# A change to a kernel

A Trainium2 kernel in raw Bass. Each change is traced through the code before it is run; then its result is given, and at the end why.

## The inputs

From the reference program:

~~~python
D_MODEL = 2048
BATCH = 1
SEQ = 256
DEPTH = 1
HEAD_DIM = 128
MOBA_HEADS = D_MODEL // (2 * HEAD_DIM)
MOBA_BLOCK = 256
MOBA_TOPK = 3
MOBA_Q_CHUNK = 64
DIFF_HEADS = D_MODEL // (4 * HEAD_DIM)
DIFF_V_DIM = 2 * HEAD_DIM
DIFF_Q_BLOCK = 128
ROT_DIM = HEAD_DIM // 4
ROPE_THETA = 500000.0
D_FF = 4 * D_MODEL
PLE_DIM = 256
NORM_EPS = 1e-6
MOBA_WIDTH = MOBA_HEADS * HEAD_DIM
DIFF_QK_WIDTH = DIFF_HEADS * 2 * HEAD_DIM
DIFF_V_WIDTH = DIFF_HEADS * DIFF_V_DIM
IN_WIDTH = 3 * MOBA_WIDTH + 2 * DIFF_QK_WIDTH + DIFF_V_WIDTH + 2 * D_MODEL
F32 = jnp.float32
D_MIX = D_MODEL
MLSTM_HEADS = 4
MLSTM_HEAD_DIM = (D_MIX // 2) // MLSTM_HEADS
MLSTM_WIDTH = MLSTM_HEADS * MLSTM_HEAD_DIM
MLSTM_CHUNK = 64
FOX_HEADS = 8
FOX_HEAD_DIM = (D_MIX - MLSTM_WIDTH) // FOX_HEADS
FOX_WIDTH = FOX_HEADS * FOX_HEAD_DIM
FOX_BLOCK = 128
D_FF_2 = ((8 * D_MODEL // 3 + 255) // 256) * 256
CONV_WIDTH = 3
EPS = 1e-6
IN_TOTAL = sum(IN_SIZES)
_drawn_inputs = setup_inputs
def setup_inputs(seed=0):
    out = dict(first_inputs(seed))
    for name, value in second_inputs(seed + 1).items():
        if name != "x":
            out[name + "_2"] = value
    return out
def setup_inputs(seed=0):
    import zlib
    import numpy as np
    out = dict(_drawn_inputs(seed))
    spreads = {}
    factors = {'diff_subln_g': 3.875,
     'g_mix_post': 4.005,
     'g_mlp_pre': 4.309,
     'g_mlp_post': 5.126,
     'g_ple_pre': 8.0,
     'g_ple_post': 5.414,
     'mix_norm_g_2': 6.448,
     'mlstm_out_g_2': 47.173,
     'fox_q_g_2': 8.0,
     'fox_k_g_2': 8.0,
     'ffn_norm_g_2': 6.694,
     'conv_b_2': 8.0,
     'ple_norm_g_2': 64.0,
     'p_2': 2.802,
     'w_ple_gate_2': 4.215,
     'w_ple_proj_2': 2.804}
    for name, (base, spread) in spreads.items():
        noise = np.random.default_rng([zlib.crc32(name.encode()), seed]).standard_normal(out[name].shape)
        drawn = base * np.exp(spread * noise) if base else spread * noise
        out[name] = __import__('jax').numpy.asarray(drawn.astype(out[name].dtype))
    for name, factor in factors.items():
        out[name] = (out[name] * factor).astype(out[name].dtype)
    return out
~~~

## The kernel

This version passes the check below. Parts that the changes do not touch are left out, as marked.

~~~python
from contextlib import ExitStack
import numpy as np
import concourse.bass as bass
from concourse import mybir
F32 = mybir.dt.float32
F32R = mybir.dt.float32r
ALU = mybir.AluOpType
ACT = mybir.ActivationFunctionType
P = 128
TOK = 256
DM = 2048
KT = DM // P
COL = 256
WIDE = 512
RING = 4
# ... lines 16 to 18 left out
FF2 = 5632
# ... lines 20 to 57 left out
G0, U0, WIDE0 = {}, {}, {}
# ... lines 59 to 65 left out
class At:
    def __init__(self, name, i=0, per_g=0, per_u=0, g=0, u=0, w=0, outer_turn=0, outer_units=0, outer_cross=0):
        self.g, self.u = G0[name] + g, U0[name] + u
        self.turn = i * (per_g // RING) + outer_turn
        self.units = i * per_u + outer_units
        self.cross = self.u - WIDE0[name] - w
        self.cross_units = i * per_u + outer_cross
    def halves(self, m):
        return 2 * self.g + m + 2 * RING * self.turn
    def unit(self, u):
        return self.u + u + self.units
    def crossed(self, u):
        return self.cross + u + self.cross_units
def at_triple(name, i, w):
    return At(name, g=8 * i, u=3 * i, w=w)
class Chain:
    def __init__(self, sem):
        self.sem, self.n, self.dyn = sem, 0, 0
# ... lines 84 to 88 left out
def loop(eng, chain, count, steps, body, start=0):
    first, outer = chain.n, chain.dyn
# ... lines 91 to 112 left out
def two_blocks(nc, a, out):
# ... lines 114 to 116 left out
    def sem(name):
        return ctx.enter_context(nc.semaphore(name))
# ... lines 119 to 121 left out
    X1 = sb("X1", [P, KT, 2, TOK], F32R)
    X2 = sb("X2", [P, KT, 2, TOK], F32R)
    G = sb("G", [P, KT, TOK])
    E = sb("E", [P, KT, TOK])
# ... lines 126 to 143 left out
    G_tok, E_tok = (b[:, :, :].rearrange("p k t -> p (k t)").rearrange("p (q d) -> p q d", q=2) for b in (G, E))
    t_tok = t[:, :, :, :].rearrange("p a b c -> p (a b c)").rearrange("p (q c) -> p q c", q=2)
    t_flat, cross_flat = (b[:, :, :, :].rearrange("p a b c -> p (a b c)") for b in (t, cross))
    cross_tok = cross_flat.rearrange("p (q c) -> p q c", q=2)
    G_flat = G[:, :, :].rearrange("p k t -> p (k t)")
    a_moved, g_moved = G_flat[:, 0:1024], G_flat[:, 1024:2048]
    conv, gelu = (G_flat[:, c:c + 1024].rearrange("p (k t) -> p k t", k=4) for c in (2048, 3072))
    def by_blocks(row):
        return row.rearrange("p (t b i) -> p b t i", t=4, b=4)
    def by_features(moved):
        return moved.rearrange("p (g t j) -> p t g j", g=8, t=4)
    def in_groups(tiles):
        return tiles.rearrange("p t (g j) -> p t g j", g=8)
# ... lines 157 to 172 left out
    G_MAX, G_DECAY = G[:, 0:4, :], G[:, 8:16, :]
    def const(name, rows=P):
# ... lines 175 to 189 left out
    def vec(name, k):
        c = col[name]
        return cols[:, bass.ds(c + k, 1)]
    raw_landed = [sem(f"raw_landed{k}") for k in range(RING)]
    const_landed, cols_landed, p_landed = (sem(n) for n in ("const_landed", "cols_landed", "p_landed"))
    first_half_landed, h_landed = [sem(f"first_half_landed{k}") for k in range(2)], sem("h_landed")
    x_landed = [sem(f"x_landed{c}") for c in range(4)]
    squares, x_squared = sem("squares"), sem("x_squared")
    x_sum_ready, col_turned = sem("x_sum_ready"), sem("col_turned")
    gain_row_landed, gain_used = [sem(f"gain_row_landed{k}") for k in range(2)], sem("gain_used")
    diag_ready, row_done, row_ready = sem("diag_ready"), sem("row_done"), sem("row_ready")
    gate_w_landed = sem("gate_w_landed")
    pair_used = sem("pair_used")
    hi_done, lo_done, half_used = sem("hi_done"), sem("lo_done"), sem("half_used")
    cross_done, evac_done = sem("cross_done"), sem("evac_done")
    x_turned, eps_ready, zeros_ready = sem("x_turned"), sem("eps_ready"), sem("zeros_ready")
    p_hi, p_ready = sem("p_hi"), sem("p_ready")
    lam_parts, lam_summed, lam_exps = (sem(n) for n in ("lam_parts", "lam_summed", "lam_exps"))
    sums_done, root_done, norm_done = sem("sums_done"), sem("root_done"), sem("norm_done")
    tile_made, tile_summed, tile_sums, tile_root, tile_norm, tile_h = (
        sem(n) for n in ("tile_made", "tile_summed", "tile_sums", "tile_root", "tile_norm", "tile_h"))
    h_ready = sem("h_ready")
    x1_hi, x1_ready = sem("x1_hi"), sem("x1_ready")
    rope_done = sem("rope_done")
    scores_done, logits_done, exp_done, probs_ready = (sem(n) for n in ("scores_done", "logits_done", "exp_done", "probs_ready"))
    probs_turned, pt_ready, pv_done = sem("probs_turned"), sem("pt_ready"), sem("pv_done")
    o_scaled, o_squares, o_turned, o_root, o_gated, o_hi, o_ready = (sem(n) for n in ("o_scaled", "o_squares", "o_turned", "o_root", "o_gated", "o_hi", "o_ready"))
    sig_done, gated, ple_gated, out_ready = (sem(n) for n in ("sig_done", "gated", "ple_gated", "out_ready"))
    conv_done, hid_done, hid_hi, hid_ready = (sem(n) for n in ("conv_done", "hid_done", "hid_hi", "hid_ready"))
    max_rows_left, decay_rows_left = (sem(n) for n in ("max_rows_left", "decay_rows_left"))
    max_rows_landed, decay_rows_landed = (sem(n) for n in ("max_rows_landed", "decay_rows_landed"))
    gates, gate_split_hi, gate_split_lo = sem("gates"), sem("gate_split_hi"), sem("gate_split_lo")
    wt_arg, wt_done, pt_gated, den_ready = (sem(n) for n in ("wt_arg", "wt_done", "pt_gated", "den_ready"))
    qk_squares, qk_root, qk_normed, qk_turned, q_ready, k_ready = (
# ... lines 224 to 229 stand in the diff
    def plan(units):
        rows = []
        for u, (form, op, k0, counts) in enumerate(units):
            for q, n in enumerate(counts):
                rows.append((u, form, op, k0 + sum(counts[:q]), n, q == 0, q == len(counts) - 1))
        return rows
# ... lines 236 to 242 left out
    GATE_BY_ROWS = [(m // 2 % 2, "wide", X1, 4 * (m // 4) + 2 * (m % 2), 2, m in (0, 2), m in (13, 15)) for m in range(16)]
    OUT2 = DOWN = plan([wide2, wide2])
    DOWN3 = [(m // 4 % 2, "wide", X2, 2 * (m % 4), 2, m % 4 == 0, False) for m in range(8)]
    DOWN3 += [(m // 2, "wide", X2, 8 + 2 * (m % 2), 2, False, m % 2 == 1) for m in range(4)]
    DOWN3 += [(u + 2, *rest) for u, *rest in plan(2 * [("wide", X2, 0, 6 * (2,))])]
    DOWN3_ENDS = (9, 11, 17, 23)
# ... lines 249 to 269 stand in the diff
    block = ctx.enter_context(nc.Block())
    @block.sync
    def _(sp):
        def load(at, g, source):
            k = at.g + g
            if not (isinstance(at.turn, int) and k + RING * at.turn < RING):
                sp.wait_ge(lo_done, at.halves(2 * g) - 2 * RING + 2)
            tiles = source.shape[0] // P
            dst = raw[:, k % RING, :, :].rearrange("p k c -> p (k c)")[:, 0:tiles * source.shape[1]]
            sp.dma_start(dst.rearrange("p (k c) -> p k c", k=tiles),
                         source.rearrange("(k p) c -> p k c", p=P)).then_inc(raw_landed[k % RING], 16)
        def wide(at, g, w, col0, row0=0, rows=2048):
            for q in range(rows // 512):
                load(at, g + q, w[bass.ds(row0 + q * 512, 512), bass.ds(col0, WIDE)])
        def unit(at, g, w, col0, row0=0, rows=2048):
# ... lines 285 to 293 left out
        def x_chunk(c):
            sp.dma_start(G[:, 4 * c:4 * c + 4, :], a["x_t"][:, c * 1024:c * 1024 + 1024].rearrange("p (k t) -> p k t", k=4)).then_inc(x_landed[c], 16)
# ... lines 296 to 298 left out
        sp.dma_start(cols[:, :], a["columns"]).then_inc(cols_landed, 16)
# ... lines 300 to 310 left out
        sp.dma_start(con[:, :], a["constants"]).then_inc(const_landed, 16)
        wide(s, 4, w_in, 2048)
        sp.dma_start(h[:, :, :], a["x"][0].rearrange("(a p) d -> p a d", p=P)).then_inc(h_landed, 16)
        for i in range(1, 4):
            heads("moba", i, 0, 1024, 2048, 6144)
        for i in range(4):
            heads("diff", i, 3072, 4096, 5120, 6144 + 1024)
# ... lines 318 to 324 stand in the diff
                s = At(name, i, 8, 2)
                for u in range(2):
                    wide(s, 4 * u, w, i * (2 * WIDE) + u * WIDE)
            loop(sp, Chain(None), 2, 0, body)
        def proj(name, w):
# ... lines 330 to 333 left out
        def wide_and_move(at, w, col0, row0, n, dst):
            wide(at, 0, w, col0, row0, 512)
            if n is not None:
                move_blocks(sp, n, dst, (0, 1), moved_by_sp)
            wide(at, 1, w, col0, row0 + 512, 1536)
# ... lines 339 to 345 stand in the diff
                    wide_and_move(s, a["w_down"][0], (u - 4) * WIDE, b * 2048, n, t_flat)
        loop(sp, Chain(None), 4, 0, ffn1)
        w = a["w_ple_gate"][0]
        for c in range(4):
            for u in range(2):
                load(At("gate1"), 2 * c + u, w[c * 512:c * 512 + 512, u * WIDE:u * WIDE + WIDE])
# ... lines 352 to 357 left out
                unit(s, 2 * u, w_in2, c + i * COL)
        loop(sp, Chain(None), 4, 0, mlstm)
        def fox(i):
            s = At("fox", i, 12, 6)
            for q in range(2):
# ... lines 363 to 377 stand in the diff
                for n in range(4):
                    wide_and_move(At(name, g=8 * pairs + 4 * n, u=2 * pairs + n, **outer), w, n * WIDE, col0, last + n if n < 2 else None, dst(n))
            else:
                s = At(name, g=8 * pairs, u=2 * pairs)
                wide(s, 0, w, 0, col0, 512)
                move_blocks(sp, last, dst(0), (0, 1), moved_by_sp)
                wide(s, 1, w, 0, col0 + 512, 512)
                wide(s, 2, w, WIDE, col0, 1024)
# ... lines 386 to 397 stand in the diff
        for n in range(7):
            leave(n + 1, n % 2, n // 2 * 512, n // 2 * 512 + 512)
        leave(8, 1, 1536, 1792)
        leave(9, 1, 1792, 2048)
        sp.wait_ge(out_landed, 16 * 9)
    @block.gpsimd
    def _(pool):
        steps = Chain(pool_steps)
        def gain_row(j, gain):
            pool.dma_start(gain_rows[:, j % 2, :], a[gain][0][(j % 4) * WIDE:(j % 4) * WIDE + WIDE].partition_broadcast(P)).then_inc(gain_row_landed[j % 2], 16)
        pool.wait_ge(rope_done, 1)
        for j in range(2):
# ... lines 410 to 415 stand in the diff
            pool.dma_start(gate_w[:, :, c0:c0 + n], w_in2[:, src:src + n].rearrange("(k p) c -> p k c", p=P)).then_inc(gate_w_landed, 16)
        gb = a["mlstm_gate_bias_2"][0]
        for r0, n, src in ((0, 4, gb[4:8]), (4, 8, a["fox_f_bias_2"][0]), (12, 4, gb[0:4])):
            pool.dma_start(small[r0:r0 + n, 40:41], src.rearrange("(k c) -> k c", c=1)).then_inc(gate_w_landed, 16)
# ... lines 420 to 427 stand in the diff
            pool.wait_ge(gain_used, j - 5)
            gain_row(j, "g_mlp_post" if j < 8 else "g_ple_post")
        for u in range(4):
            pool.wait_ge(evac_done, U0["proj2"] + u + 1)
            pool.dma_start(ple_kept[:, u * WIDE:u * WIDE + WIDE].rearrange("(q p) c -> p q c", p=P), E_tok[:, :, u * WIDE:u * WIDE + WIDE]).then_inc(ple_left, 16)
        pool.wait_ge(gates, 12)
        pool.dma_start(gate_rows[8:16, :], GR[4:12, 4]).then_inc(decay_rows_left, 16)
        pool.wait_ge(gates, 21)
        pool.dma_start(gate_rows[0:4, :], pads[0][:, P:384]).then_inc(max_rows_left, 16)
        pool.wait_ge(max_rows_left, 16)
        pool.dma_start(G_MAX, gate_rows[0:4, :].partition_broadcast(P)).then_inc(max_rows_landed, 16)
# ... lines 439 to 449 stand in the diff
        A = nc.scalar.activation
        def hi(at, m):
            k = 2 * at.g + m + LEAD
            if isinstance(at.turn, int) and k + 8 * at.turn in (0, 2):
                act.wait_ge(first_half_landed[k // 2], 16)
            else:
                act.wait_ge(raw_landed[(k // 2) % RING], 16 * (k // 2 // RING + 1) + 16 * at.turn)
            if not (isinstance(at.turn, int) and k + 8 * at.turn < RING):
                act.wait_ge(half_used, k - RING + 1 + 8 * at.turn)
            A(split[:, k % RING, :, 0, :], raw[:, (k // 2) % RING, HALF * (k % 2):HALF * (k % 2) + HALF, :], ACT.Copy).then_inc(hi_done, 1)
        def evac(at, m, u):
            s = (at.u + u) % 2
            act.wait_ge(half_used, at.halves(m) + 1)
            A(cross[:, s], ps[:, 2 * s:2 * s + 2, TOK:512], ACT.Copy).then_inc(cross_done, 1)
        def each_half(at, rows, after, final=False, split_made=None, begun=0):
            for m, (u, form, _, _, _, _, last) in enumerate(rows):
                if m >= begun and not (final and m + LEAD >= len(rows)):
                    hi(at, m)
                if split_made:
                    split_made(m)
                if last and form != "wide":
                    evac(at, m, u)
                after(m)
        def gained_hi_tile(q):
            for pair in range(2):
                act.wait_ge(x_turned, TURNED3 + 2 * q + pair + 1)
                for kt in (2 * pair, 2 * pair + 1):
                    ins = A(X1[:, kt, 0, q * P:q * P + P], pw[:, 2 * q + pair, kt % 2 * P:kt % 2 * P + P], ACT.Copy, scale=vec("g_ple_pre", kt))
                ins.then_inc(x1_hi, 1)
        def root(k):
            act.wait_ge(sums_done, k + 1)
            A(norm_root[:, k, :], norm_ms[:, k, :], ACT.Sqrt, bias=eps_col, scale=1.0 / DM).then_inc(root_done, 1)
        def row(r, bank, dst):
            act.wait_ge(row_done, r)
            A(dst, pw[:, bank, 0:TOK], ACT.Copy).then_inc(row_ready, 1)
        def square(k, c, tokens, tiles=(0, 1)):
            for q in tiles:
                if squared(k) or c or q:
                    act.wait_ge(squares, squared(k) + 2 * c + q)
                A(junk[:, :], tokens(q), ACT.Square, accum_out=norm_sq[:, k, q, c:c + 1]).then_inc(squares, 1)
        def square_h(k, c):
            square(k, c, lambda q: h[:, q, columns(c)])
        def gained_hi(e, c, gain):
            for pair in range(2):
                act.wait_ge(x_turned, turned(e) + 2 * c + pair + 1)
                for k in range(2):
# ... lines 496 to 501 stand in the diff
        for c in range(4):
            act.wait_ge(x_landed[c], 16)
            for kt in range(4 * c, 4 * c + 4):
                ins = A(X1[:, kt, 0, :], G[:, kt, :], ACT.Copy, scale=vec("g_mix_pre", kt))
                if kt % 2:
                    ins.then_inc(x1_hi, 1)
            if c < LEAD:
                hi(At("moba"), c - LEAD)
        def set_up_steps(m):
# ... lines 511 to 513 left out
            if m == 5:
                act.wait_ge(sums_done, 1)
                A(rn[:, 0, :], pw[:, 0, 0:TOK], ACT.Sqrt, bias=eps_col, scale=1.0 / DM).then_inc(root_done, 1)
# ... lines 517 to 526 left out
        def copy_pt(k, heads, turned_probs=PT):
            for hh in range(heads):
                act.wait_ge(probs_turned, k + hh + 1)
                A(turned_probs[:, hh, :], pw[:, hh, 0:384], ACT.Copy).then_inc(pt_ready, 1)
# ... lines 531 to 534 left out
        def o_square(values, scale=(1.0, 1.0)):
# ... lines 536 to 600 left out
        def branch(n):
            s = at_triple("branch", n, 3 * n)
            def after(m):
# ... lines 604 to 608 left out
                    o_norm(3)
                if n == 0 and m == 8:
                    diff_hi(3)
                if m == 7:
                    if n:
# ... lines 614 to 624 stand in the diff
                kt = 4 * c + 2 * pair
                A(X1[:, kt:kt + 2, 0, :], pw[:, 2 * (c % 2) + pair, :].rearrange("p (k t) -> p k t", k=2), ACT.Copy).then_inc(x1_hi, 1)
        for n in range(4):
            branch(n)
        def plain(name, rows, g=0, u=0, per=(4, 2), **outer):
# ... lines 630 to 632 left out
        def embed(k, operand):
            act.wait_ge(p_landed, 16 * (k + 1))
            A(operand[:, :, 0, :], emb[k], ACT.Copy).then_inc(p_hi, 1)
        def out1(i):
            s = At("out1", i, 8, 2)
            def after(m):
# ... lines 639 to 641 left out
                if m % 8 == 7:
                    u = m // 8
                    act.wait_ge(half_used, s.halves(m) + 1)
# ... lines 645 to 649 left out
        def proj_unit(at, u, g0, banks=None):
            if u % 2 == 0:
                act.wait_ge(pair_used, g0 + u // 2 + 1)
            else:
                act.wait_ge(half_used, at.halves(u) + 1)
            act.wait_ge(evac_done, at.unit(u))
            s = (at.u + u) % 2
            A(E_tok[:, :, columns(u)], ps[:, 2 * s:2 * s + 2, :] if banks is None else banks, ACT.Copy).then_inc(evac_done, 1)
# ... lines 658 to 669 left out
        def keep_tokens(s, m, u, k, func):
            act.wait_ge(half_used, s.halves(m) + 1)
# ... lines 672 to 678 left out
        def hidden_hi(k, tiles):
            for pair in range(2):
                p0 = 2 * pair
                A(in_groups(X2[:, 4 * k + p0:4 * k + p0 + 2, 0, :]), tiles[:, p0:p0 + 2], ACT.Copy).then_inc(hid_hi, 1)
        def ffn1(b):
# ... lines 684 to 690 stand in the diff
                def after(m):
                    if first and i == 0:
                        if m == 0:
                            square_h(2, 0)
                            gained_hi(2, 3, "g_mlp_pre")
# ... lines 696 to 927 left out
        fox(0)
        fox(1)
        def out2(i):
            s = At("out2", i, 8, 2)
# ... lines 932 to 941 stand in the diff
        act.wait_ge(evac_done, U0["out2"] + 4)
        square_h(7, 3)
        def ffn2(name, b, pairs, c0):
            outer = dict(outer_turn=b * 12, outer_units=b * 12)
            def finish(i):
                act.wait_ge(hid_done, c0 + i + 1)
                hidden_hi(i, in_groups(conv))
            def up(i):
                s = At(name, i, 8, 2, **outer)
                c = c0 + i
                def after(m):
                    if c == 0:
                        if m == 0:
                            gained_hi(5, 3, "ffn_norm_g_2")
# ... lines 956 to 961 stand in the diff
                        keep_tokens(s, m, m // 8, 7, ACT.Copy)
                    if m == 12:
                        wait_for_move(act, FFN2_MOVES + 2 * c)
                        A(in_groups(a_pad[:, :, 2:TOK + 2]), by_features(a_moved), ACT.Copy).then_inc(padded, 1)
                    if m == 14:
                        act.wait_ge(conv_done, c + 1)
                        for j in range(4):
                            ins = A(gelu[:, j, :], conv[:, j, :], ACT.Gelu, bias=vec("conv_b_2", 4 * c + j))
                        ins.then_inc(sig_done, 1)
                each_half(s, UP, after)
            def down(i):
                each_half(At(name, i, 8, 2, g=8 * pairs, u=2 * pairs, **outer), DOWN, lambda m: finish(pairs - 1) if i == 0 and m == 4 else None)
            def last_down(s):
# ... lines 975 to 984 stand in the diff
            if name == "ffn2":
                down(0)
                down(1)
            else:
                last_down(At(name, g=8 * pairs, u=2 * pairs))
# ... lines 990 to 992 left out
        def last_gate(s):
# ... lines 994 to 997 left out
            A(t_tok[:, 0, :], ps[:, bank, :], ACT.Sigmoid, scale=norm_col[:, 8, 0:1]).then_inc(sig_done, 1)
            act.wait_ge(half_used, s.halves(15) + 1)
            A(t_tok[:, 1, 0:TOK], ps[:, bank + 1, 0:TOK], ACT.Sigmoid, scale=norm_col[:, 8, 1:2]).then_inc(sig_done, 1)
            A(t_tok[:, 1, TOK:512], ps[:, bank + 1, TOK:512], ACT.Sigmoid, scale=norm_col[:, 8, 1:2]).then_inc(sig_done, 1)
        def gate2(i):
            s = At("gate2", i, 8, 2)
            def after(m):
                if i == 0 and m == 1:
                    act.wait_ge(evac_done, U0["ffn2b"] + 10)
# ... lines 1007 to 1023 left out
    def _(dve):
        steps = Chain(dve_steps)
        TT, STT = nc.vector.tensor_tensor, nc.vector.scalar_tensor_tensor
        def settled():
            dve.wait_ge(dve_steps, steps.done())
        def lo(at, m):
            k = 2 * at.g + m + LEAD
            dve.wait_ge(hi_done, k + 1 + 8 * at.turn)
            TT(split[:, k % RING, :, 1, :], raw[:, (k // 2) % RING, HALF * (k % 2):HALF * (k % 2) + HALF, :],
               split[:, k % RING, :, 0, :], ALU.subtract).then_inc(lo_done, 1)
        def evac(at, u, dst):
            s = (at.u + u) % 2
            dve.wait_ge(cross_done, at.crossed(u) + 1)
            TT(dst, ps[:, 2 * s:2 * s + 2, 0:TOK], cross[:, s], ALU.add).then_inc(evac_done, 1)
        def evac_normed(at, u, dst, norm):
# ... lines 1039 to 1042 left out
            TT(dst, dst, over(norm, 2), ALU.mult).then_inc(evac_done, 1)
        def evac_tokens(at, u, k, dst):
# ... lines 1045 to 1049 left out
            nc.vector.tensor_scalar(dst[:, 1, :], dst[:, 1, :], norm_col[:, k, 1:2], None, ALU.mult).then_inc(evac_done, 1)
        def evac_values(at, u, k):
            evac_tokens(at, u, k, V)
        def gained_lo(e, c, gain):
            for pair in range(2):
                dve.wait_ge(x1_hi, made(e) + 2 * c + pair + 1)
                for k in range(2):
# ... lines 1057 to 1062 stand in the diff
            for kt in (2 * pair, 2 * pair + 1):
                ins = STT(X1[:, kt, 1, ts], pw[:, 2 * q + pair, kt % 2 * P:kt % 2 * P + P], vec("g_ple_pre", kt), X1[:, kt, 0, ts], ALU.mult, ALU.subtract)
            ins.then_inc(x1_ready, 1)
        def wide_sums(at, m, u):
            dve.wait_ge(half_used, at.halves(m) + 1)
            s = (at.u + u) % 2
            return ps[:, 2 * s:2 * s + 2, :]
        def evaced(at, u):
            dve.wait_ge(evac_done, at.unit(u) + 1)
        def each_half(at, rows, after, final=False, begun=0):
            for m in range(len(rows)):
                if m >= begun and not (final and m + LEAD >= len(rows)):
                    lo(at, m)
                after(m)
# ... lines 1077 to 1091 left out
        def add_normed_tile(c, q, done):
            STT(h[:, q, columns(c)], G_tok[:, q, columns(c)], norm_col[:, 3, q:q + 1], h[:, q, columns(c)], ALU.mult, ALU.add).then_inc(done, 1)
# ... lines 1094 to 1156 left out
        def logits(scores, k, tables, scale, probs=PR):
# ... lines 1158 to 1177 left out
        def o_scale(n, values, dst, more=None):
# ... lines 1179 to 1259 left out
        def branch(n):
            s = at_triple("branch", n, 3 * n)
            cs = columns(n)
            def after(m):
# ... lines 1264 to 1270 left out
                    diff_lo(3)
                if m == 11:
                    dve.wait_ge(evac_done, s.unit(1))
                    TT(G_tok[:, :, cs], G_tok[:, :, cs], wide_sums(s, 11, 1), ALU.mult).then_inc(evac_done, 1)
                if m == 15:
# ... lines 1276 to 1287 stand in the diff
                kt = 4 * c + 2 * pair
                TT(X1[:, kt:kt + 2, 1, :], pw[:, 2 * (c % 2) + pair, :].rearrange("p (k t) -> p k t", k=2), X1[:, kt:kt + 2, 0, :],
                   ALU.subtract).then_inc(x1_ready, 1)
        for n in range(4):
            branch(n)
        def embed(k, operand):
            dve.wait_ge(p_hi, k + 1)
            TT(operand[:, :, 1, :], emb[k], operand[:, :, 0, :], ALU.subtract).then_inc(p_ready, 1)
        def out1(i):
            s = At("out1", i, 8, 2)
            def after(m):
# ... lines 1299 to 1301 left out
                if m % 8 == 7:
# ... lines 1303 to 1308 left out
                    TT(G_tok[:, :, columns(n)], wide_sums(s, m, m // 8), row, ALU.mult).then_inc(evac_done, 1)
# ... lines 1310 to 1313 left out
        dve.wait_ge(evac_done, U0["out1"] + 4)
# ... lines 1315 to 1332 left out
        def hidden_lo(k, n, tiles):
            for pair in range(2):
                dve.wait_ge(hid_hi, n + pair + 1)
                p0 = 2 * pair
                hi_part, lo_part = (in_groups(X2[:, 4 * k + p0:4 * k + p0 + 2, part, :]) for part in range(2))
                TT(lo_part, tiles[:, p0:p0 + 2], hi_part, ALU.subtract).then_inc(hid_ready, 1)
        def ffn1(b):
            first = isinstance(b, int) and b == 0
            last = isinstance(b, int) and b == 3
            outer = dict(outer_turn=b * 8, outer_units=b * 8)
# ... lines 1343 to 1361 left out
            def down(i):
                s = At("ffn1", i, 8, 2, g=16, u=4, **outer)
                def after(m):
# ... lines 1365 to 1369 left out
                    if m % 8 == 7:
                        u = m // 8
                        dst = G_tok[:, :, columns(2 * i + u)]
# ... lines 1373 to 1474 left out
        def gate_steps(m):
# ... lines 1476 to 1495 left out
            if m == 8:
# ... lines 1497 to 1501 left out
                for k in range(8):
                    src, dst, back = pads[k % 2], pads[1 - k % 2], 1 << k
# ... lines 1504 to 1564 left out
        def fox(i):
# ... lines 1566 to 1579 left out
            def decay(q):
                for hh in range(2):
                    rows = G_DECAY[:, 2 * q + hh, :]
# ... lines 1583 to 1622 left out
        def add_h(at, m, u, n):
            cs = columns(n)
            dve.wait_ge(evac_done, at.unit(u))
            TT(h[:, :, cs], h[:, :, cs], wide_sums(at, m, u), ALU.add).then_inc(evac_done, 1)
        def out2(i):
            s = At("out2", i, 8, 2)
# ... lines 1629 to 1638 stand in the diff
        steps.step(nc.vector.memset(a_pad[:, :, 0:2], 0.0))
        def ffn2(name, b, pairs, c0):
            outer = dict(outer_turn=b * 12, outer_units=b * 12)
            def gate_hidden(i):
                c = c0 + i
                wait_for_move(dve, FFN2_MOVES + 2 * c + 1)
                dve.wait_ge(sig_done, 4 + c + 1)
                TT(in_groups(conv), by_features(g_moved), in_groups(gelu), ALU.mult).then_inc(hid_done, 1)
# ... lines 1647 to 1685 left out
            def down(i):
                s = At(name, i, 8, 2, g=8 * pairs, u=2 * pairs, **outer)
                def after(m):
                    if i == 0:
                        finish_last(m)
                    if m % 8 == 7:
                        add_h(s, m, m // 8, 2 * i + m // 8)
                each_half(s, DOWN, after)
# ... lines 1694 to 1704 stand in the diff
            if name == "ffn2":
                down(0)
                down(1)
            else:
                last_down(At(name, g=8 * pairs, u=2 * pairs))
# ... lines 1710 to 1712 left out
        def gated_tile(sig, q, c0, c1):
# ... lines 1714 to 1717 left out
            TT(h[:, q, cs], h[:, q, cs], t_tok[:, q, c0:c1], ALU.add).then_inc(out_ready, 1)
        def gate2(i):
# ... lines 1720 to 1747 left out
    def _(pe):
# ... lines 1749 to 1769 left out
        def wide_tile(banks, x, w, start, stop, tokens):
            for q in tokens:
                dst = banks[:, q, :].rearrange("p (a c) -> p a c", a=2)
# ... lines 1773 to 1777 left out
        def each_half(at, rows, ready=None, before=None, start=0, amid=None):
            for m, (u, form, op, k0, per, first, last) in list(enumerate(rows))[start:]:
                if before:
                    before(m)
                if first:
                    unit_start(at, u)
                if ready:
                    ready(m, u, k0 + per)
                pe.wait_ge(lo_done, at.halves(m) + 1)
                if amid and m >= 14:
                    blocks(at, m, u, form, op, 0, range(k0, k0 + 2), first, False)
                    amid(m)
                    blocks(at, m, u, form, op, 2, range(k0 + 2, k0 + per), False, last).then_inc(half_used, 1)
                else:
                    blocks(at, m, u, form, op, 0, range(k0, k0 + per), first, last).then_inc(half_used, 1)
        def by_tiles(at, rows, m0, before, amid=None):
# ... lines 1794 to 1819 left out
        def turn(e, c, rows=h):
            if c >= 2:
                pe.wait_ge(x1_ready, made(e) + 2 * c - 2)
            for pair in range(2):
                for k in range(2):
                    kt = 4 * c + 2 * pair + k
                    for q in range(2):
                        ins = T(pw[:, 2 * (c % 2) + pair, k * TOK + q * P:k * TOK + q * P + P], rows[:, q, kt * P:kt * P + P], ident)
                ins.then_inc(x_turned, 1)
# ... lines 1829 to 1922 left out
        def weigh_diff(j):
            pe.wait_ge(evac_done, U0["diff"] + 3 * (j - j % 2) + 3)
# ... lines 1925 to 1929 left out
        def branch(n):
            def before(m):
                if n == 0 and m == 3:
                    turn_o(2, 0, O1)
                    weigh_diff(3)
                if n == 0 and m == 8:
                    pe.wait_ge(o_ready, 11)
# ... lines 1937 to 1949 stand in the diff
        def last_mix(m):
            if m == 3:
                pe.wait_ge(gated, 4)
                turn(1, 3, G_tok)
# ... lines 1954 to 1958 left out
        def proj_unit(at, u, op, tile, banks=None):
# ... lines 1960 to 1962 left out
            if u % 2 == 0:
                pe.wait_ge(lo_done, at.halves(2 * g) + 2)
            first = blocks(at, 2 * g, u, "wide", op, u % 2, (tile,), True, False, banks=banks)
            last = blocks(at, 2 * g + 1, u, "wide", op, u % 2, (tile + 1,), False, True, banks=banks)
            if u % 2 == 0:
                last.then_inc(pair_used, 1)
            else:
                first.then_inc(half_used, 1)
                last.then_inc(half_used, 1)
# ... lines 1972 to 1978 left out
        pe.wait_ge(evac_done, U0["proj1"] + 2)
        turn_normed(2, 0, 1)
        def ffn1(b):
            outer = dict(outer_turn=b * 8, outer_units=b * 8)
# ... lines 1983 to 1985 left out
            def hidden(m, u, upto):
# ... lines 1987 to 2012 left out
        def last_turns(m):
            if m in (5, 8):
                turn_normed(3, 1, 2 + m // 8)
        at = At("gate1")
        by_tiles(at, GATE_BY_ROWS, 0, gate1_before, gate1_amid)
        each_half(at, GATE_BY_ROWS, x1_is(3), last_turns, start=4)
# ... lines 2019 to 2115 left out
        fox(1)
        def out2(i):
            s = At("out2", i, 8, 2)
            def before(m):
                if i == 0:
# ... lines 2121 to 2130 stand in the diff
        def ffn2(name, b, pairs, c0):
            outer = dict(outer_turn=b * 12, outer_units=b * 12)
            def start_up(m):
                if m == 1:
                    pe.wait_ge(evac_done, U0["out2"] + 4)
                    turn(5, 3)
            def hidden(m, u, upto):
                if u == 0:
                    pe.wait_ge(hid_ready, 32 + 2 * c0 + upto // 2)
            for i in range(pairs):
                each_half(At(name, i, 8, 2, **outer), UP, x1_is(5), start_up if c0 + i == 0 else None)
            if name == "ffn2":
# ... lines 2143 to 2154 stand in the diff
        def gate2_turn(m):
            if m == 2:
                pe.wait_ge(evac_done, U0["ffn2b"] + 10)
                turn(6, 3)
        each_half(At("gate2"), GATE, x1_is(6), gate2_turn)
# ... lines 2160 to 2179 left out
~~~

## The check

Each version is built for the chip and then run in the instruction-level simulator with its race detector on. The run must end, and the outputs must be finite and agree with the reference within bounds. A version can fail by a data race, a semaphore race, a deadlock, NaN or inf, wrong values, a read of memory that it has not written, or a refusal by the build. The simulator fills memory that was never written with NaN and refuses most reads of bytes that still belong to an earlier tile. The race detector takes semaphore waits and drains, with what follows from them, as order. Queue order serves between TensorE's matmuls and transposes, except in the row-tile case below; on another engine it does not order a compute instruction's write after an earlier compute instruction's read, whatever the distance. It also counts as data races, when nothing orders them, two engines on one PSUM bank and 32-partition quadrant, reads included; two matmuls from different row tiles of one tiling mode into one bank and quadrant; and two Pool instructions in which different Q7 cores both read or both write the same 16 partitions, the cores being counted from each operand's start partition. A wait on an engine's compute instruction covers its earlier compute instructions. Most reads of SBUF or PSUM bytes last written under another tensor's name are refused, padding included.

## Change 1, to the kernel above

~~~diff
--- before.py
+++ after.py
@@ -224,6 +224,7 @@
         sem(n) for n in ("qk_squares", "qk_root", "qk_normed", "qk_turned", "q_ready", "k_ready"))
     tokens_kept, blocks_made, padded = (sem(n) for n in ("tokens_kept", "blocks_made", "padded"))
     moved_by_sp, moved_by_pool = sem("moved_by_sp"), sem("moved_by_pool")
+    second_by_sp, second_by_pool = sem("second_by_sp"), sem("second_by_pool")
     out_landed = sem("out_landed")
     ple_left, ple_back = sem("ple_left"), sem("ple_back")
     act_steps, dve_steps, pool_steps = sem("act_steps"), sem("dve_steps"), sem("pool_steps")
@@ -249,21 +250,25 @@
     FOX = plan(2 * [tokens1, tokens1, tokens1])
     def columns(n):
         return slice(n * WIDE, n * WIDE + WIDE) if isinstance(n, int) else bass.ds(n * WIDE, WIDE)
-    SHIFT = {e: 2 * (e > 2) for e in range(7)}
+    TURNED = {1: -6, 2: 2, 3: 12, 4: 20, 5: 22, 6: 24}
     def turned(e):
-        return 8 * (e - 1) + SHIFT[e]
+        return TURNED[e]
     def made(e):
-        return 8 * e + SHIFT[e]
-    TURNED3, MADE3 = 16, 24
+        return 8 * e + 2 * (e > 2)
+    TURNED3, MADE3 = 10, 24
     def squared(k):
         return 8 * (k - 1)
-    FFN2_MOVES = 16
-    def move_blocks(queue, n, dst, quadrants, moved):
+    MIX_MOVES, FFN1_MOVES, OUT2_MOVES, FFN2_MOVES, DOWN3_MOVES = 0, 3, 19, 22, 44
+    MIX_MOVED = [E[:, 4 * c:4 * c + 4, :].rearrange("p k t -> p (k t)") for c in range(3)]
+    DOWN3_ROUTES = [(cross_flat, t_flat), (a_moved, g_moved), (cross_flat, t_flat)]
+    DOWN3_BY_SP = [moved_by_sp, second_by_sp, moved_by_sp]
+    DOWN3_BY_POOL = [moved_by_pool, second_by_pool, moved_by_pool]
+    def move_blocks(queue, n, dst, quadrants, moved, src=cross_flat):
         queue.wait_ge(blocks_made, n + 1)
         for a in quadrants:
             for b in range(4):
-                src = cross_flat[32 * a:32 * a + 32].rearrange("p (q b c) -> p q b c", q=2, b=4)[:, :, b, :]
-                queue.dma_start(dst[32 * b:32 * b + 32].rearrange("p (q a c) -> p q a c", q=2, a=4)[:, :, a, :], src).then_inc(moved, 16)
+                rows = src[32 * a:32 * a + 32].rearrange("p (q b c) -> p q b c", q=2, b=4)[:, :, b, :]
+                queue.dma_start(dst[32 * b:32 * b + 32].rearrange("p (q a c) -> p q a c", q=2, a=4)[:, :, a, :], rows).then_inc(moved, 16)
     def wait_for_move(eng, n):
         eng.wait_ge(moved_by_sp, 128 * (n + 1))
         eng.wait_ge(moved_by_pool, 128 * (n + 1))
@@ -318,7 +323,10 @@
         for n in range(4):
             s = at_triple("branch", n, 3 * n)
             wide(s, 0, w_in, 8192 + n * WIDE)
-            wide(s, 4, a["w_br_moba"][0], n * WIDE, rows=1024)
+            wide(s, 4, a["w_br_moba"][0], n * WIDE, rows=512)
+            if n:
+                move_blocks(sp, MIX_MOVES + n - 1, MIX_MOVED[n - 1], (0, 1), moved_by_sp)
+            wide(s, 5, a["w_br_moba"][0], n * WIDE, 512, 512)
             wide(s, 6, a["w_br_diff"][0], n * WIDE, rows=1024)
         def square(name, w):
             def body(i):
@@ -339,7 +347,7 @@
         def ffn1(b):
             for u in range(8):
                 s = At("ffn1", g=4 * u, u=u, outer_turn=b * 8, outer_units=b * 8)
-                n = b * 4 + (u - 2) if 2 <= u < 6 else None
+                n = FFN1_MOVES + b * 4 + (u - 2) if 2 <= u < 6 else None
                 if u < 4:
                     wide_and_move(s, a["w_up"][0], b * 2048 + u * WIDE, 0, n, t_flat)
                 else:
@@ -363,15 +371,16 @@
                 for u, c in enumerate((4104, 5128, 6152)):
                     unit(s, 6 * q + 2 * u, w_in2, c + q * COL + i * (2 * COL))
         loop(sp, Chain(None), 2, 0, fox)
-        square("out2", a["w_out_2"][0])
+        for u in range(4):
+            wide_and_move(At("out2", g=4 * u, u=u), a["w_out_2"][0], u * WIDE, 0, OUT2_MOVES + u - 2 if u > 1 else None, t_flat)
         def ffn2(name, b, pairs, c0):
             outer = dict(outer_turn=b * 12, outer_units=b * 12)
             col0 = c0 * WIDE
             def dst(u):
                 return g_moved if u % 2 else a_moved
             for u in range(2 * pairs):
-                n = FFN2_MOVES + 2 * c0 + u - 2 if u > 1 else None
-                wide_and_move(At(name, g=4 * u, u=u, **outer), a["w_up_2"][0], u % 2 * FF2 + col0 + u // 2 * WIDE, 0, n, dst(u))
+                n = FFN2_MOVES + 2 * c0 + u - 2 if u > 1 else OUT2_MOVES + 2 if c0 + u == 0 else None
+                wide_and_move(At(name, g=4 * u, u=u, **outer), a["w_up_2"][0], u % 2 * FF2 + col0 + u // 2 * WIDE, 0, n, t_flat if c0 + u == 0 else dst(u))
             last = FFN2_MOVES + 2 * c0 + 2 * pairs - 2
             w = a["w_down_2"][0]
             if name == "ffn2":
@@ -386,12 +395,21 @@
                 wide(s, 4, w, 0, col0 + 1024, 512)
                 move_blocks(sp, last + 1, dst(1), (0, 1), moved_by_sp)
                 wide(s, 5, w, WIDE, col0 + 1024, 512)
-                for n in range(2, 4):
-                    wide(s, 3 * n, w, n * WIDE, col0, 1536)
+                wide(s, 6, w, 2 * WIDE, col0, 1536)
+                wide(s, 9, w, 3 * WIDE, col0, 512)
+                for n in range(2):
+                    src, moved_to = DOWN3_ROUTES[n]
+                    move_blocks(sp, DOWN3_MOVES + n, moved_to, (0, 1), DOWN3_BY_SP[n], src)
+                    wide(s, 10 + n, w, 3 * WIDE, col0 + 512 + 512 * n, 512)
         ffn2("ffn2", 0, 4, 0)
         ffn2("ffn2", 1, 4, 4)
         ffn2("ffn2b", 0, 3, 8)
-        square("gate2", a["w_ple_gate_2"][0])
+        w = a["w_ple_gate_2"][0]
+        wide(At("gate2"), 0, w, 0, 0, 1024)
+        move_blocks(sp, DOWN3_MOVES + 2, t_flat, (0, 1), moved_by_sp)
+        wide(At("gate2"), 2, w, 0, 1024, 1024)
+        for u in range(1, 4):
+            wide(At("gate2", g=4 * u, u=u), 0, w, u * WIDE)
         def leave(ready, q, c0, c1):
             sp.wait_ge(out_ready, ready)
             sp.dma_start(out[0, q * P:q * P + P, c0:c1], h[:, q, c0:c1]).then_inc(out_landed, 16)
@@ -410,6 +428,8 @@
             gain_row(j, "g_mix_post")
         pool.wait_ge(o_ready, 12)
         pool.dma_start(emb[0], a["p_t"][:, :].rearrange("p (k t) -> p k t", k=2)).then_inc(p_landed, 16)
+        for n in range(3):
+            move_blocks(pool, MIX_MOVES + n, MIX_MOVED[n], (2, 3), moved_by_pool)
         pool.wait_ge(gated, 4)
         w_in2 = a["w_in_2"][0]
         for c0, n, src in ((0, 4, 4100), (4, 8, 7176), (12, 4, 4096)):
@@ -420,8 +440,8 @@
         for j in range(2, 6):
             pool.wait_ge(evac_done, U0["out1"] + j - 1)
             gain_row(j, "g_mix_post" if j < 4 else "g_mlp_post")
-        for n in range(FFN2_MOVES):
-            move_blocks(pool, n, t_flat, (2, 3), moved_by_pool)
+        for n in range(16):
+            move_blocks(pool, FFN1_MOVES + n, t_flat, (2, 3), moved_by_pool)
         pool.wait_ge(hid_ready, 32)
         pool.dma_start(emb[1], a["p_2_t"][:, :].rearrange("p (k t) -> p k t", k=2)).then_inc(p_landed, 16)
         for j in range(6, 12):
@@ -439,11 +459,16 @@
         pool.wait_ge(decay_rows_left, 16)
         pool.dma_start(G_DECAY, gate_rows[8:16, :].partition_broadcast(P)).then_inc(decay_rows_landed, 16)
         pool.wait_ge(ple_left, 16 * 4)
+        for n in range(3):
+            move_blocks(pool, OUT2_MOVES + n, t_flat, (2, 3), moved_by_pool)
         for n in range(FFT2 // 2):
             move_blocks(pool, FFN2_MOVES + n, g_moved if n % 2 else a_moved, (2, 3), moved_by_pool)
         pool.wait_ge(hid_ready, 32 + FFT2 // 2)
         for q in range(2):
             pool.dma_start(E_tok[:, q, :], ple_kept[q * P:q * P + P, :]).then_inc(ple_back, 16)
+        for n in range(3):
+            src, moved_to = DOWN3_ROUTES[n]
+            move_blocks(pool, DOWN3_MOVES + n, moved_to, (2, 3), DOWN3_BY_POOL[n], src)
     @block.scalar
     def _(act):
         steps = Chain(act_steps)
@@ -496,6 +521,12 @@
                     kt = 4 * c + 2 * pair + k
                     ins = A(X1[:, kt, 0, :], pw[:, 2 * (c % 2) + pair, k * TOK:k * TOK + TOK], ACT.Copy, scale=vec(gain, kt))
                 ins.then_inc(x1_hi, 1)
+        def gained_hi_moved(c, gain, moved_to):
+            for k in range(4):
+                kt = 4 * c + k
+                ins = A(X1[:, kt, 0, :].rearrange("p (g j) -> p g j", g=8), by_features(moved_to)[:, k], ACT.Copy, scale=vec(gain, kt))
+                if k % 2:
+                    ins.then_inc(x1_hi, 1)
         act.wait_ge(eps_ready, 1)
         A(small[:, 62:63], eps_col, ACT.Sqrt)
         act.wait_ge(cols_landed, 16)
@@ -614,11 +645,17 @@
                         act.wait_ge(gated, n)
                     token_unit(s, 7, 0, ACT.Sigmoid, lambda q: t_tok[:, q, :])
                 if n == 3 and m == 9:
-                    mix_hi(0)
-                    mix_hi(1)
-                if n == 3 and m == 13:
-                    mix_hi(2)
+                    act.wait_ge(half_used, s.halves(7) + 1)
+                    mix_hi_moved(0)
+                    mix_hi_moved(1)
+                if n == 3 and m == 12:
+                    mix_hi_moved(2)
             each_half(s, BRANCH, after)
+        def mix_hi_moved(c):
+            wait_for_move(act, MIX_MOVES + c)
+            for pair in range(2):
+                kt = 4 * c + 2 * pair
+                A(in_groups(X1[:, kt:kt + 2, 0, :]), by_features(MIX_MOVED[c])[:, 2 * pair:2 * pair + 2], ACT.Copy).then_inc(x1_hi, 1)
         def mix_hi(c):
             for pair in range(2):
                 act.wait_ge(x_turned, turned(1) + 2 * c + pair + 1)
@@ -684,7 +721,7 @@
             first = isinstance(b, int) and b == 0
             outer = dict(outer_turn=b * 8, outer_units=b * 8)
             def finish(k):
-                wait_for_move(act, b * 4 + k)
+                wait_for_move(act, FFN1_MOVES + b * 4 + k)
                 hidden_hi(k, by_features(t_flat))
             def up(i):
                 s = At("ffn1", i, 8, 2, **outer)
@@ -932,10 +969,12 @@
             def after(m):
                 if i == 0:
                     finish_fox(1, m)
-                if m % 8 == 3 and (i or m > 7):
+                if m % 8 == 4 and (i or m > 7):
                     n = 2 * i + m // 8 - 1
+                    act.wait_ge(evac_done, U0["out2"] + n + 1)
                     square_h(7, n)
-                    gained_hi(5, n, "ffn_norm_g_2")
+                    wait_for_move(act, OUT2_MOVES + n)
+                    gained_hi_moved(n, "ffn_norm_g_2", t_flat)
             each_half(s, OUT2, after)
         out2(0)
         out2(1)
@@ -956,6 +995,7 @@
                             root(7)
                         if m == 7:
                             act.wait_ge(norm_done, 8)
+                            act.wait_ge(x1_ready, made(5) + 6)
                     if m == 4 and i:
                         finish(i - 1)
                     if m % 8 == 7:
@@ -975,10 +1015,16 @@
                 def after(m):
                     if m == 4:
                         finish(pairs - 1)
-                    if m in (13, 15, 21):
-                        n = (13, 15, 21).index(m)
+                    if m in (14, 16, 22):
+                        n = (14, 16, 22).index(m)
+                        act.wait_ge(evac_done, U0["ffn2b"] + 6 + n + 1)
                         square_h(8, n)
-                        gained_hi(6, n, "ple_norm_g_2")
+                        if n == 1:
+                            act.wait_ge(second_by_sp, 128)
+                            act.wait_ge(second_by_pool, 128)
+                        else:
+                            wait_for_move(act, DOWN3_MOVES + n // 2)
+                        gained_hi_moved(n, "ple_norm_g_2", DOWN3_ROUTES[n][1])
                 each_half(s, DOWN3, after)
             for i in range(pairs):
                 up(i)
@@ -1057,6 +1103,18 @@
                     kt = 4 * c + 2 * pair + k
                     ins = STT(X1[:, kt, 1, :], pw[:, 2 * (c % 2) + pair, k * TOK:k * TOK + TOK], vec(gain, kt), X1[:, kt, 0, :], ALU.mult, ALU.subtract)
                 ins.then_inc(x1_ready, 1)
+        def gained_lo_moved(e, c, gain, moved_to):
+            for pair in range(2):
+                dve.wait_ge(x1_hi, made(e) + 2 * c + pair + 1)
+                for k in (2 * pair, 2 * pair + 1):
+                    kt = 4 * c + k
+                    hi_part, lo_part = (X1[:, kt, part, :].rearrange("p (g j) -> p g j", g=8) for part in range(2))
+                    ins = STT(lo_part, by_features(moved_to)[:, k], vec(gain, kt), hi_part, ALU.mult, ALU.subtract)
+                ins.then_inc(x1_ready, 1)
+        def turn_rows(rows, c, src=cross_flat):
+            for q in range(2):
+                ins = nc.vector.transpose(src[:, q * WIDE:q * WIDE + WIDE], by_blocks(rows[:, q, columns(c)]))
+            ins.then_inc(blocks_made, 1)
         def gained_lo_pair(q, pair):
             dve.wait_ge(x1_hi, MADE3 + 2 * q + pair + 1)
             ts = slice(q * P, q * P + P)
@@ -1276,12 +1334,23 @@
                     TT(t_tok, t_tok, wide_sums(s, 15, 2), ALU.mult).then_inc(evac_done, 1)
                     evaced(s, 2)
                     TT(G_tok[:, :, cs], G_tok[:, :, cs], t_tok, ALU.add).then_inc(gated, 1)
+                    if n < 3:
+                        dve.wait_ge(gated, n + 1)
+                        if n:
+                            wait_for_move(dve, MIX_MOVES + n - 1)
+                        turn_rows(G_tok, n)
                 if n == 3 and m == 9:
-                    mix_lo(0)
-                    mix_lo(1)
-                if n == 3 and m == 13:
-                    mix_lo(2)
+                    mix_lo_moved(0)
+                    mix_lo_moved(1)
+                if n == 3 and m == 12:
+                    mix_lo_moved(2)
             each_half(s, BRANCH, after)
+        def mix_lo_moved(c):
+            for pair in range(2):
+                dve.wait_ge(x1_hi, made(1) + 2 * c + pair + 1)
+                kt = 4 * c + 2 * pair
+                hi_part, lo_part = (in_groups(X1[:, kt:kt + 2, part, :]) for part in range(2))
+                TT(lo_part, by_features(MIX_MOVED[c])[:, 2 * pair:2 * pair + 2], hi_part, ALU.subtract).then_inc(x1_ready, 1)
         def mix_lo(c):
             for pair in range(2):
                 dve.wait_ge(x1_hi, made(1) + 2 * c + pair + 1)
@@ -1629,10 +1698,14 @@
             def after(m):
                 if i == 0 and m == 2:
                     finish_fox(1)
-                if m % 8 == 4 and (i or m > 7):
-                    gained_lo(5, 2 * i + m // 8 - 1, "ffn_norm_g_2")
+                if m % 8 == 5 and (i or m > 7):
+                    gained_lo_moved(5, 2 * i + m // 8 - 1, "ffn_norm_g_2", t_flat)
                 if m % 8 == 7:
-                    add_h(s, m, m // 8, 2 * i + m // 8)
+                    n = 2 * i + m // 8
+                    add_h(s, m, m // 8, n)
+                    if n < 3:
+                        evaced(s, m // 8)
+                        turn_rows(h, n)
             each_half(s, OUT2, after)
         out2(0)
         out2(1)
@@ -1694,11 +1767,15 @@
             def last_down(s):
                 def after(m):
                     finish_last(m)
-                    if m in (14, 16, 22):
-                        gained_lo(6, (14, 16, 22).index(m), "ple_norm_g_2")
+                    if m in (15, 17, 23):
+                        n = (15, 17, 23).index(m)
+                        gained_lo_moved(6, n, "ple_norm_g_2", DOWN3_ROUTES[n][1])
                     if m in DOWN3_ENDS:
                         n = DOWN3_ENDS.index(m)
                         add_h(s, m, n, n)
+                        if n < 3:
+                            evaced(s, n)
+                            turn_rows(h, n, DOWN3_ROUTES[n][0])
                 each_half(s, DOWN3, after)
             for i in range(pairs):
                 up(i)
@@ -1937,13 +2014,6 @@
                     turn_o(3, 0, O1)
                 if n == 0 and m == 12:
                     pe.wait_ge(o_ready, 12)
-                if n == 3 and m == 9:
-                    pe.wait_ge(gated, 2)
-                    turn(1, 0, G_tok)
-                    turn(1, 1, G_tok)
-                if n == 3 and m == 13:
-                    pe.wait_ge(gated, 3)
-                    turn(1, 2, G_tok)
             each_half(at_triple("branch", n, 3 * n), BRANCH, None, before)
         for n in range(4):
             branch(n)
@@ -2121,10 +2191,6 @@
                     finish_fox(s, 1, m)
                     if m == 7:
                         pe.wait_ge(o_ready, 24)
-                if m % 8 == 2 and (i or m > 7):
-                    u = 2 * i + m // 8 - 1
-                    pe.wait_ge(evac_done, U0["out2"] + u + 1)
-                    turn(5, u)
             each_half(s, OUT2, None, before)
         out2(0)
         out2(1)
@@ -2143,12 +2209,7 @@
                 for i in range(2):
                     each_half(At(name, i, 8, 2, g=8 * pairs, u=2 * pairs, **outer), DOWN, hidden)
             else:
-                each_half(At(name, g=8 * pairs, u=2 * pairs), DOWN3, hidden, last_turns)
-        def last_turns(m):
-            if m in (12, 14, 20):
-                u = (12, 14, 20).index(m)
-                pe.wait_ge(evac_done, U0["ffn2b"] + 6 + u + 1)
-                turn(6, u)
+                each_half(At(name, g=8 * pairs, u=2 * pairs), DOWN3, hidden)
         ffn2("ffn2", 0, 4, 0)
         ffn2("ffn2", 1, 4, 4)
         ffn2("ffn2b", 0, 3, 8)
~~~

### Trace

1. The hunks, in order.
 - New semaphores `second_by_sp` and `second_by_pool`.
 - A `TURNED` table replaces the formula. Move numbers become MIX 0, FFN1 3, OUT2 19, FFN2 22, DOWN3 44. New buffers are `MIX_MOVED` in E and `DOWN3_ROUTES`, and `move_blocks` gets `src`.
 - SP: moves between the branch loads, renumbered ffn1, unrolled out2, the ffn2 unit 0 move, DOWN3 moves, gate2 split around a move.
 - Pool: the same moves for quadrants 2 and 3.
 - ACT: `gained_hi_moved`, `mix_hi_moved`, later slots, a wait on `x1_ready`.
 - DVE: `gained_lo_moved`, `mix_lo_moved`, `turn_rows`.
 - PE: turns 0 to 2 of e = 1, 5 and 6 removed.

2. Does `x_turned` still count right? Each turn adds 2. For e=1 only c=3 remains: the waits are -6+6+1=1 and 2. e=2 runs from 2 to 10, and `TURNED3`=10. The old e=3 span was 16 to 26, ten increments, so e=4 starts at 20 and ends at 28. e=5, c=3 waits for 22+6+1=29 and 30. e=6, c=3 waits for 31 and 32. The table agrees. `x1_hi` and `x1_ready` still get two per c, so `made` holds.

3. Do the move numbers cover one another? MIX has 3, FFN1 16 (3 to 18), OUT2 3 (19 to 21), FFN2 22 (22 to 43), DOWN3 3 (44 to 46). Each queue adds 2*4*16=128 per move. Move 45 counts on the second pair, so move 46 brings the first pair to 128*46. ACT waits on `DOWN3_MOVES + n // 2`: 44 for n=0 (128*45), 45 for n=2 (128*46). Those match.

4. Could increments of another move meet one of those waits? MIX: DVE waits for move n-1 before turn n. OUT2: DVE at global m=13 waits for `x1_hi` from ACT, which waited for move 19, before turn 1 at m=15. Turn 2 at m=23 follows m=21 likewise. DOWN3: move 45 can fly beside 44 but uses its own semaphores; move 46 needs turn 2 at m=17, after DVE m=15 took `x1_hi` that implies 44 done. No mix-up of increments is possible.

5. Is the layout right? `by_blocks` gives (b,t,i) and the transpose swaps 32x32 blocks: partition feature i in token quadrant a, free (q,b,t,token j). The move sends b to partitions 32b and fills (q,a,t,j). `by_features` reads g=(q,a), t, j, so partition 32b+i, tile t is feature 128t+32b+i, and token 128q+32a+j. That is X1's layout. Shapes are [P,2,8,32] against `in_groups`, and [P,8,32] for the gained forms. The operands are VectorE and ScalarE on SBUF, legal; the Trainium skill describes the DVE transpose as 32x32 blocks, which is what the moves need.

6. X1 overwrite without the PE turns. Mix: branch 3's gate unit is halves 0 to 7; ACT has `act.wait_ge(half_used, s.halves(7) + 1)`, and DVE follows through `x1_hi`. Out2: ACT waits for `evac_done` of unit n, which came after `half_used` of an out2 half, so PE has passed fox. Out2 itself uses X2, as `DOWN` and the X2 rows suggest; `wide2` is left out. DOWN3: the `evac_done` wait again follows all up matmuls. Closed.

7. Cross, t, E and G bytes. `turn_rows` writes cross only after the earlier move out of it is known complete (step 4); `DOWN3_ROUTES[1]` writes `a_moved`, last read by ACT for the pad, which the convolution depends on. `g_moved` was last read in `gate_hidden`, earlier on DVE than turn 1, whose completion SP and Pool wait for. Move 46 overwrites `t_flat` after DVE's m=15 reads. Move 21's `t_flat` against ACT's `keep_tokens` at ffn2 m=7: `act.wait_ge(x1_ready, made(5) + 6)` closes it, as n=2 is the last DVE reader. E before `proj1`: its other users in the attention phase and the place of `emb[0]` are in lines left out; proj writes E_tok only after the mix reads. h and G_tok rows are read after `evaced` and the `gated` wait, so not before they land.

8. Deadlock in branches. SP branch n: load 4, then wait `blocks_made` n, made at branch n-1, m=15. That DVE point needs only halves up to 15+LEAD, LEAD at most 4, so branch n's loads 0 and 1, already issued. DVE's wait for move n-1 at branch n, m=15 comes after loads 5 to 7, which follow SP's move. Pool needs `o_ready` 12, due by branch 0 m=12, before move 0. ACT m=12 in branch 3 needs move 2, which needs branch 2's end only. No cycle.

9. Deadlock in out2. ACT at m=12 has taken at most half 16, load 8, which precedes move 19; load 8 needs lo of halves 8 and 9. At m=20, half 24 is load 12, before move 20. At m=28, half 32 is ffn2 load 0, before move 21. Pool is past `ple_left` by then. Good.

10. Deadlock in DOWN3. Loads 0 to 9 precede move 44; ACT m=14 needs at most half 18, load 9. Move 45 follows load 10; m=16 needs half 20, load 10. Move 46 follows gate2 loads 0 and 1; m=22 needs half 26, gate2 half 2, load 1. The turns are at m=9, 11, 17, each before the ACT wait for them, and DVE m=17 needs only ACT m=16. Pool waits for `hid_ready` 54, due near m=5. The margins are exact at LEAD 4, and hold.

11. SP weights: `wide(s, 5, ..., 512, 512)` and the loads at 9, 10, 11 (rows `col0`, +512, +1024) reproduce the old rows. Unrolled out2 has 2*(G0+4u+q), equal to the old i*8 form. gate2 is rows 0 to 1023 and 1024 to 2047, then units 1 to 3. Same order.

12. PW banks: turn(1,3), turn(5,3) and turn(6,3) still wait on `x1_ready` at made+4, after the previous readers. turn(2,0) loses a predecessor only. Nothing new collides.

13. Weighing. No printed line yields a fault. The riskiest new access is DVE's read of move 21's `t_flat` with ACT's later write there, closed by the `x1_ready` wait; next come the exact load slots of step 10. What remains is unseen use of E and of cross in hidden lines. The forecast is that the version passes.

Verdict before the run: it passes the check (chance of passing: 82 in 100).

### Result

The version passed the check. It also gave the right result on a Trainium2 chip.

## Why change 1 passed

A near version failed with a semaphore race:

~~~text
SemaphoreRace: Activation (I-5860) waits for semaphore $194 moved_by_sp >= 5760, which can be met by SP (I-1406) (incremented it to 5648), SP (I-1407) (incremented it to 5664), SP (I-1408) (incremented it to 5680), SP (I-1409) (incremented it to 5696), SP (I-1410) (incremented it to 5712), SP (I-1411) (incremented it to 5728), SP (I-1412) (incremented it to 5744), SP (I-1413) (incremented it to 5760) and also by SP (I-1417) (incremented it to 5776), SP (I-1418) (incremented it to 5792), SP (I-1419) (incremented it to 5808), SP (I-1420) (incremented it to 5824), SP (I-1421) (incremented it to 5840), SP (I-1422) (incremented it to 5856), SP (I-1423) (incremented it to 5872), SP (I-1424) (incre [cut]
~~~

From that version to this one (the hunks that bear on the fault; one other is left out):

~~~diff
--- before.py
+++ after.py
@@ -225,4 +225,5 @@
     tokens_kept, blocks_made, padded = (sem(n) for n in ("tokens_kept", "blocks_made", "padded"))
     moved_by_sp, moved_by_pool = sem("moved_by_sp"), sem("moved_by_pool")
+    second_by_sp, second_by_pool = sem("second_by_sp"), sem("second_by_pool")
     out_landed = sem("out_landed")
     ple_left, ple_back = sem("ple_left"), sem("ple_back")
@@ -261,4 +262,6 @@
     MIX_MOVED = [E[:, 4 * c:4 * c + 4, :].rearrange("p k t -> p (k t)") for c in range(3)]
     DOWN3_ROUTES = [(cross_flat, t_flat), (a_moved, g_moved), (cross_flat, t_flat)]
+    DOWN3_BY_SP = [moved_by_sp, second_by_sp, moved_by_sp]
+    DOWN3_BY_POOL = [moved_by_pool, second_by_pool, moved_by_pool]
     def move_blocks(queue, n, dst, quadrants, moved, src=cross_flat):
         queue.wait_ge(blocks_made, n + 1)
@@ -397,5 +400,5 @@
                 for n in range(2):
                     src, moved_to = DOWN3_ROUTES[n]
-                    move_blocks(sp, DOWN3_MOVES + n, moved_to, (0, 1), moved_by_sp, src)
+                    move_blocks(sp, DOWN3_MOVES + n, moved_to, (0, 1), DOWN3_BY_SP[n], src)
                     wide(s, 10 + n, w, 3 * WIDE, col0 + 512 + 512 * n, 512)
         ffn2("ffn2", 0, 4, 0)
@@ -466,5 +469,5 @@
         for n in range(3):
             src, moved_to = DOWN3_ROUTES[n]
-            move_blocks(pool, DOWN3_MOVES + n, moved_to, (2, 3), moved_by_pool, src)
+            move_blocks(pool, DOWN3_MOVES + n, moved_to, (2, 3), DOWN3_BY_POOL[n], src)
     @block.scalar
     def _(act):
@@ -519,6 +522,5 @@
                     ins = A(X1[:, kt, 0, :], pw[:, 2 * (c % 2) + pair, k * TOK:k * TOK + TOK], ACT.Copy, scale=vec(gain, kt))
                 ins.then_inc(x1_hi, 1)
-        def gained_hi_moved(n, c, gain, moved_to):
-            wait_for_move(act, n)
+        def gained_hi_moved(c, gain, moved_to):
             for k in range(4):
                 kt = 4 * c + k
@@ -1017,5 +1020,10 @@
                         act.wait_ge(evac_done, U0["ffn2b"] + 6 + n + 1)
                         square_h(8, n)
-                        gained_hi_moved(DOWN3_MOVES + n, n, "ple_norm_g_2", DOWN3_ROUTES[n][1])
+                        if n == 1:
+                            act.wait_ge(second_by_sp, 128)
+                            act.wait_ge(second_by_pool, 128)
+                        else:
+                            wait_for_move(act, DOWN3_MOVES + n // 2)
+                        gained_hi_moved(n, "ple_norm_g_2", DOWN3_ROUTES[n][1])
                 each_half(s, DOWN3, after)
             for i in range(pairs):
~~~

The easiest place to break is the DOWN3 pair of moves 44 and 45. Turn 0 is made by DVE at m = 9 into `cross_flat`, and turn 1 at m = 11 into `a_moved`. ACT waits for move 44 only at m = 14. Neither SP nor Pool waits for that ACT wait to pass, or for the DMAs of move 44 to complete, before move 45: `move_blocks` waits only for `blocks_made`, and SP's load 10 between the two moves waits only for `lo_done` of halves up to 13, whose `hi` ACT issues before m = 14. So the DMAs of move 45 can increment while that wait is open.

In the near version both moves increment `moved_by_sp`. The message shows it: Activation waits for >= 5760, which is 128 * 45 (moves 0 to 44). That value can be met by eight SP increments from 5648 to 5760, and also by 5776 and up, which belong to move 45. The rule comes from the message and the check: an increment that a wait does not count must be ordered after that wait or after the increments that it counts. The Trainium skill gives the physical reason: with two DMAs in flight on one semaphore, the later one's early completions can fill the count.

`DOWN3_BY_SP` and `DOWN3_BY_POOL` give move 45 its own semaphores, waited at 128, which is 8 DMAs of 16. Move 46 returns to the first pair safely. Its turn at m = 17 follows DVE's `x1_hi` wait at m = 15, and ACT gave that only after its wait for move 44. ACT then waits for 128 * 46.

The trace in hindsight. The forecast was right. Step 4 decided it: "move 45 can fly beside 44 but uses its own semaphores", with move 46 held back by DVE at m = 15. Step 3's counts agree with the message's 5760. One detail of step 10 is not exact: DVE at m = 17 needs more than ACT's m = 16, because its `lo` also waits for the `hi` that ACT issues at m = 17. That `hi` comes before ACT's wait at m = 22, so the conclusion stands. Steps 8 to 10 rested on LEAD, whose value is left out; the pass settles that these slots do not deadlock. Step 7 left open the unseen uses of E, step 13 those of E and cross, and step 6 the plan `wide2`; the simulator pass settles these for the check, and the chip run gave the right result.

To carry over. When several DMA moves share a counting semaphore, check for each wait whether the next move can be issued before that wait has passed. If nothing orders its increments after the wait or after the increments that the wait counts, the two moves need such an order, different semaphores, or a wait that counts both.
